# A change to a kernel

A Trainium2 kernel in Tile for eight cores. Each change is traced through the code before it is run; then its result is given, and at the end why.

## The inputs

From the reference program:

~~~python
D_MODEL = 2048
BATCH = 1
SEQ = 512
DEPTH = 1
HEAD_DIM = D_MODEL // 16
N_HEADS_MOBA = 6
N_HEADS_FOX = 6
N_HEADS_MEM = 4
W_MOBA = N_HEADS_MOBA * HEAD_DIM
W_FOX = N_HEADS_FOX * HEAD_DIM
W_MEM = N_HEADS_MEM * HEAD_DIM
MIX_WIDTH = W_MOBA + W_FOX + W_MEM
IN_WIDTH = 4 * W_MOBA + 4 * W_FOX + N_HEADS_FOX + 2 * W_MEM
N_MEM = 256
MOBA_BLOCK = 256
MOBA_TOPK = 3
MOBA_Q_CHUNK = 16
FOX_Q_BLOCK = 128
T5_BUCKETS = 32
T5_MAX_DIST = 128
EPS = 1e-6
NEG = -1e30
kernel_name = "hybrid_moba_fox_memory_parallel_heads"
_drawn_inputs = setup_float32
def setup_float32(seed: int = 0) -> dict:
    key = jax.random.key(0)
    ks = jax.random.split(key, 11)
    f32 = jnp.float32
    x = jax.random.normal(ks[0], (BATCH, SEQ, D_MODEL), f32)
    mem = jax.random.normal(ks[1], (BATCH, N_MEM, D_MODEL), f32)
    w_in = jax.random.normal(ks[2], (DEPTH, D_MODEL, IN_WIDTH), f32) * D_MODEL ** -0.5
    b_forget = 2.0 + 0.5 * jax.random.normal(ks[3], (DEPTH, N_HEADS_FOX), f32)
    w_mem_kv = jax.random.normal(ks[4], (DEPTH, D_MODEL, 2 * W_MEM), f32) * D_MODEL ** -0.5
    w_out = jax.random.normal(ks[5], (DEPTH, MIX_WIDTH, D_MODEL), f32) * MIX_WIDTH ** -0.5
    g_pre = 1.0 + 0.1 * jax.random.normal(ks[6], (DEPTH, D_MODEL), f32)
    g_post = 1.0 + 0.1 * jax.random.normal(ks[7], (DEPTH, D_MODEL), f32)
    g_mem = 1.0 + 0.1 * jax.random.normal(ks[8], (DEPTH, D_MODEL), f32)
    rel_bias = 0.5 * jax.random.normal(ks[9], (N_HEADS_MOBA, T5_BUCKETS), f32)
    return {"x": x, "mem": mem, "w_in": w_in, "b_forget": b_forget, "w_mem_kv": w_mem_kv,
            "w_out": w_out, "g_pre": g_pre, "g_post": g_post, "g_mem": g_mem,
            "rel_bias": rel_bias}
def setup_float32(seed=0):
    import zlib
    import numpy as np
    out = dict(_drawn_inputs(seed))
    spreads = {}
    factors = {'g_mem': 2.897}
    for name, (base, spread) in spreads.items():
        noise = np.random.default_rng([zlib.crc32(name.encode()), seed]).standard_normal(out[name].shape)
        drawn = base * np.exp(spread * noise) if base else spread * noise
        out[name] = jnp.asarray(drawn.astype(out[name].dtype))
    for name, factor in factors.items():
        out[name] = (out[name] * factor).astype(out[name].dtype)
    return out
def setup_inputs():
    return {k: jnp.asarray(v).astype(jnp.bfloat16) for k, v in setup_float32(0).items()}
~~~

## The kernel

This version passes the check below. Lines that stand in the diff are not repeated here, as marked.

~~~python
import math
import numpy as np
import concourse.bass as bass
from concourse import mybir
from concourse.libnrt import PhysicalAddress, get_dma_mask_from_physical, logical_to_physical_core_id
BF16 = mybir.dt.bfloat16
F32 = mybir.dt.float32
ACT = mybir.ActivationFunctionType
ALU = mybir.AluOpType
S, D, DH = 512, 2048, 128
KT = D // 128
NT = S // 128
EPS = 1e-6
BIG = 1e30
SCALE = DH ** -0.5
NKEY = (256, 256, 384, 512)
GROUPS = [list(range(8))]
def input_shard_spec():
    return {}
def _bucket(d):
    n = max(d, 0)
    if n < 16:
        return n
    nf = np.float32(n)
    large = 16 + int(np.float32(np.log(nf / np.float32(16)) / np.float32(math.log(8.0))) * np.float32(16))
    return min(large, 31)
def _constants():
    import ml_dtypes
    bf = ml_dtypes.bfloat16
    ident = np.eye(128, dtype=np.float32)
    tri = np.tril(np.ones((128, 128)))
    maskd = np.where(tri > 0, 0.0, BIG)
    mask = np.zeros((128, 2, 256), np.float32)
    mask[:, 0, :128] = maskd
    mask[:, 0, 128:] = BIG
    mask[:, 1, 128:] = maskd
    selp = np.zeros((128, 2, 32), np.float32)
    for p in range(128):
        selp[p, 0, p % 16] = 1.0
        selp[p, 1, 16 + p % 16] = 1.0
    grp = (np.arange(128)[:, None] % 16 == np.arange(128)[None, :] % 16).astype(np.float32) / D
    ncum = np.zeros((128, 256), np.float32)
    ncum[:, :128] = -np.triu(np.ones((128, 128)))
    ncum[:, 128:] = -1.0
    strip = np.zeros((33, 768), np.float32)
    for m in range(768):
        d = 511 - m
        if d < 0:
# ... lines 49 to 67 stand in the diff
        tc.sbuf_pool(name="const", bufs=1) as const,
        tc.sbuf_pool(name="big", bufs=1) as big,
# ... lines 70 to 81 stand in the diff
        strip_c = const.tile([33, 768], BF16, name="strip_c")
        strip_s = const.tile([6, 768], BF16, name="strip_s")
# ... lines 84 to 97 stand in the diff
        xh = [[big.tile([128, 2, 1024], BF16, name=f"xh{h}{a}") for a in range(2)] for h in range(2)]
        wqa = big.tile([128, 8, 256], BF16, name="wqa")
        wqb = big.tile([128, 8, 256], BF16, name="wqb")
        wk = big.tile([128, KT, 256], BF16, name="wk")
        wv = big.tile([128, KT, 264], BF16, name="wv")
        wg = big.tile([128, KT, 256], BF16, name="wg")
        wo = big.tile([128, 2, D], BF16, name="wo")
        mn = big.tile([128, 2, D], BF16, name="mn")
        mT = big.tile([128, KT, 256], BF16, name="mT")
        hT = [big.tile([128, KT, 256], BF16, name=f"hT{h}") for h in range(2)]
        qT = [big.tile([128, 2, 256], BF16, name=f"qT{h}") for h in range(2)]
        kT = [big.tile([128, 2, 256], BF16, name=f"kT{h}") for h in range(2)]
        vt = [big.tile([128, 256], BF16, name=f"v{t}") for t in range(NT)]
        gate = [big.tile([128, 2, 256], F32, name=f"gate{h}") for h in range(2)]
        yT = [big.tile([128, 2, 128], BF16, name=f"yT{t}") for t in range(NT)]
        nbias = [big.tile([128, 2, NKEY[t]], F32, name=f"nbias{t}") for t in range(NT)]
        recv = [big.tile([128, D], BF16, name=f"recv{t}") for t in range(NT)]
        fin01 = big.tile([128, 8, 2, 256], BF16, name="fin01")
        fin2 = big.tile([128, 8, 256], BF16, name="fin2")
        fin3 = big.tile([128, 8, 256], BF16, name="fin3")
        bias_r = big.tile([128, 2, 640], BF16, name="bias_r")
        carry = big.tile([128, 2], F32, name="carry")
        rstd = [None] * 2
        bc = [big.tile([128, 256], F32, name=f"bc{h}") for h in range(2)]
        bcq = [big.tile([128, 256], F32, name=f"bcq{h}") for h in range(2)]
        def ld(dst, src, **kw):
            nc.sync.dma_start(out=dst, in_=src, **kw)
        def load_x(h, a, parts=1):
            w = 1024 // parts
            for i in range(parts):
                c = a * 1024 + i * w
                ld(xh[h][a][:, :, i * w:(i + 1) * w], x[0, h * 256:(h + 1) * 256, c:c + w].rearrange("(t p) d -> p t d", p=128))
        def cols(src, col, n, k0=0, k1=KT):
            return src[0, k0 * 128:k1 * 128, bass.ds(col, n)].rearrange("(k p) c -> p k c", p=128)
        load_x(0, 0, 2)
        nc.scalar.dma_start(out=ident, in_=id_d[:, :])
        nc.scalar.dma_start(out=grow[0:16, :], in_=g_pre[0, :].rearrange("(k p) -> k p", p=128))
        nc.scalar.dma_start(out=grow[16:32, :], in_=g_mem[0, :].rearrange("(k p) -> k p", p=128))
        nc.scalar.dma_start(out=strip_c[:], in_=strip_d[:, :])
        nc.vector.memset(relw[:], 1.0)
# ... lines 138 to 144 stand in the diff
        nc.gpsimd.memset(vt[3][:], 0.0)
        pid = nc.partition_id()
        i3 = pid % 3
        m2 = pid % 2
        is_mem = (9 - pid) >> 3
        is_fox = (pid + 3) >> 3
        def within(v, hi):
            return nc.s_assert_within(v, 0, hi, skip_runtime_bounds_check_because="sum of role offsets over the eight core indices")
# ... lines 153 to 178 stand in the diff
                for i in range(4):
                    k = a * 8 + kk + i
                    if kk:
                        nc.scalar.activation(out=dstT[:, k, :], in_=pt[:, i, :], func=ACT.Copy, scale=gT[:, g0 + k:g0 + k + 1])
                    else:
                        nc.vector.tensor_scalar(out=dstT[:, k, :], in0=pt[:, i, :], scalar1=gT[:, g0 + k:g0 + k + 1], scalar2=None, op0=ALU.mult)
        def mean_square_part(part, ms, a):
            junk = work.tile([128, 1024], BF16, name="junk", tag="junk", bufs=1)
# ... lines 187 to 213 stand in the diff
        def proj_scaled(w, src, bc, dst):
# ... lines 215 to 239 stand in the diff
                    nc.tensor.matmul(s[:, 256:n], lhsT=q, rhs=kT[1][:, h, :n - 256], start=True, stop=True, skip_group_check=True)
                sb = soft.tile([128, 512], F32, name="sb", tag="sb", bufs=2)
                nm = stat.tile([128, 1], F32, name="nm", tag="nm")
                nc.vector.tensor_tensor_reduce(out=sb[:, :n], in0=s[:, :n], in1=nbias[t][:, h, :], scale=1.0, scalar=3.0e38, op0=ALU.add, op1=ALU.min, accum_out=nm[:])
                p = soft.tile([128, 512], BF16, name="p", tag="p", bufs=3)
                sm = stat.tile([128, 1], F32, name="sm", tag="sm")
                nc.scalar.activation(out=p[:, :n], in_=sb[:, :n], func=ACT.Exp, bias=nm[:], scale=-1.0, accum_out=sm[:])
                ps.append((p, sm))
            return ps
        def normalise(t, ps):
            n = NKEY[t]
            res = []
            for p, sm in ps:
                rs = stat.tile([128, 1], F32, name="rs", tag="rs")
                nc.vector.reciprocal(rs[:], sm[:])
                pn = soft.tile([128, 512], BF16, name="pn", tag="pn")
                nc.vector.tensor_scalar(out=pn[:, :n], in0=p[:, :n], scalar1=rs[:], scalar2=None, op0=ALU.mult)
                res.append(pn)
            return res
        def p_transpose(t, pns):
# ... lines 260 to 266 stand in the diff
                    nc.scalar.copy(pT[:, h, :jn, :], pt[:, :jn, :])
                else:
                    nc.vector.tensor_copy(pT[:, h, :jn, :], pt[:, :jn, :])
# ... lines 270 to 276 stand in the diff
            nc.vector.scalar_tensor_tensor(out=yT[t][:], in0=o[:], scalar=0.5, in1=gate[t // 2][:, :, (t % 2) * 128:(t % 2 + 1) * 128], op0=ALU.mult, op1=ALU.mult)
# ... lines 278 to 284 stand in the diff
                    nc.scalar.copy(osb[:, c * 512:(c + 1) * 512], ps[:])
                else:
                    nc.vector.tensor_copy(osb[:, c * 512:(c + 1) * 512], ps[:])
# ... lines 288 to 294 stand in the diff
            junk = work.tile([128, 256], BF16, name="junk2", tag="junk2", bufs=1)
            ss = stat.tile([128, 1], F32, name="ss2", tag="ss2")
            nc.scalar.activation(out=junk[:], in_=po[:], func=ACT.Square, accum_out=ss[:])
# ... lines 298 to 304 stand in the diff
                nc.gpsimd.tensor_tensor(out=r2[:], in0=r2[:], in1=nhalf[:, 0:1], op=ALU.pow)
                nc.vector.scalar_tensor_tensor(out=dst, in0=og[:], scalar=r2[:], in1=xres[:, t, :], op0=ALU.mult, op1=ALU.add)
            return finish
        def gather_store(fin, sem, tiles, engines):
            flat = fin[:] if len(tiles) == 1 else fin[:].rearrange("p r a n -> p r (a n)")
            for arm in tc.SwitchCoreId([mybir.EngineType.Pool] + [e.engine for e in engines], n=512):
                rank = arm.logical % 8
                base = arm.logical - rank
                def mask_to_zero(r):
                    here = logical_to_physical_core_id(base + r, arm.node_id_4, trn_type="TRN2")
                    there = logical_to_physical_core_id(base, arm.node_id_4, trn_type="TRN2")
                    return get_dma_mask_from_physical(here, there), PhysicalAddress.from_phys(there, node_id=arm.node_id_4)
                if rank:
                    dma_mask, pa = mask_to_zero(rank)
                    cc.remote_dma(flat[:, rank, :], flat[:, 0, :], remote_sem=sem, pid=pa.pnc, routing_id=pa.rid, dma_engine_mask=dma_mask)
                else:
                    total = sum(bin(mask_to_zero(r)[0]).count("1") for r in range(1, 8))
                    cc.wait_inc(sem, total, acquire=[flat])
                    i = 0
                    for a, t in enumerate(tiles):
                        src = fin[:] if len(tiles) == 1 else fin[:, :, a, :]
                        dst = out[0, t * 128:(t + 1) * 128, :].rearrange("(r h) (c n) -> c h r n", r=8, c=8)
                        for c in range(8):
                            engines[i % len(engines)].dma_start(out=dst[c], in_=src[16 * c:16 * c + 16, :, :])
# ... lines 329 to 337 stand in the diff
                nc.scalar.copy(nbias[2][:, h, :], pb[:, 128:512])
                nc.vector.tensor_copy(nbias[3][:, h, :], pb[:])
        def bias_mem():
            for t in range(NT):
                nc.gpsimd.memset(nbias[t][:, :, 0:256], 0.0)
                if NKEY[t] > 256:
                    nc.gpsimd.memset(nbias[t][:, :, 256:], BIG)
        def fox_nlf(fz):
            az = stat.tile([128, 2, 2], F32, name="az", tag="az")
            nc.vector.tensor_scalar(out=az[:], in0=fz[:], scalar1=-1.0, scalar2=None, op0=ALU.mult)
            nc.vector.tensor_tensor(out=az[:], in0=az[:], in1=fz[:], op=ALU.max)
            nc.scalar.activation(out=az[:], in_=az[:], func=ACT.Exp, scale=-1.0)
            nc.scalar.activation(out=az[:], in_=az[:], func=ACT.Ln, bias=1.0)
            nlf = stat.tile([128, 2, 2], F32, name="nlf", tag="nlf")
# ... lines 352 to 365 stand in the diff
                nc.vector.tensor_copy(carry[:], psc[:, :, 255])
                for a in range(2):
                    for h in range(2):
                        nc.vector.tensor_tensor(out=nbias[a][:, h, :], in0=psc[:, h, :], in1=mask[:, a, :], op=ALU.add)
            else:
                for h in range(2):
                    nc.vector.scalar_tensor_tensor(out=nbias[2][:, h, 256:384], in0=psc[:, h, 0:128], scalar=carry[:, h:h + 1], in1=mask[:, 0, 0:128], op0=ALU.add, op1=ALU.add)
# ... lines 373 to 388 stand in the diff
                strips()
            mean_square_part(xh[0][a], ms, a)
            for k in range(8 * a, 8 * a + 8):
# ... lines 392 to 500 stand in the diff
            gather_store(fin01, cc.sems[4], [0, 1], [nc.sync])
            values(3, pT3)
            out_proj(3)
            reduce_rows(2, fins[2])()
            gather_store(fin2, cc.sems[5], [2], [nc.sync])
            reduce_rows(3, fins[3])()
            gather_store(fin3, cc.sems[6], [3], [nc.sync, nc.scalar])
~~~

## The check

Each version is built for the chip and then run in the instruction-level simulator with its race detector on. The run must end, and the outputs must be finite and agree with the reference within bounds. A version can fail by a data race, a semaphore race, a deadlock, NaN or inf, wrong values, a read of memory that it has not written, or a refusal by the build. The simulator fills memory that was never written with NaN and refuses most reads of bytes that still belong to an earlier tile. Tile gives a tile its slot at its first write; tiles of one tag take their slots in the order in which the code first writes them, while other ready work may be reordered; a deadlock over slots is found when the kernel is built.

## Change 1, to the kernel above

~~~diff
--- before.py
+++ after.py
@@ -49,19 +49,20 @@
             strip[32, m] = BIG
         else:
             strip[_bucket(d), m] = -1.0
-    cb = np.concatenate([ident[::-1], mask.reshape(128, 512), selp.reshape(128, 64)], axis=1).astype(bf)
-    cf = np.concatenate([ident, grp, ncum], axis=1).astype(np.float32)
-    return ident.astype(bf), cb, cf, strip.astype(bf)
+    fox = np.concatenate([mask.reshape(128, 512), ncum], axis=1).astype(bf)
+    return ident.astype(bf), ident[::-1].astype(bf), fox, selp.reshape(128, 64).astype(bf), grp, strip.astype(bf)
 def kernel(tc, ins, outs):
     import contextlib
     nc = tc.nc
     out = outs[0]
     x, mem, w_in, w_kv, w_out = ins["x"], ins["mem"], ins["w_in"], ins["w_mem_kv"], ins["w_out"]
     g_pre, g_post, g_mem, rel_bias, b_forget = ins["g_pre"], ins["g_post"], ins["g_mem"], ins["rel_bias"], ins["b_forget"]
-    id_np, cb_np, cf_np, strip_np = _constants()
+    id_np, flip_np, fox_np, sel_np, grp_np, strip_np = _constants()
     id_d = nc.inline_tensor(id_np, name="id_const")
-    cb_d = nc.inline_tensor(cb_np, name="cb_const")
-    cf_d = nc.inline_tensor(cf_np, name="cf_const")
+    flip_d = nc.inline_tensor(flip_np, name="flip_const")
+    fox_d = nc.inline_tensor(fox_np, name="fox_const")
+    sel_d = nc.inline_tensor(sel_np, name="sel_const")
+    grp_d = nc.inline_tensor(grp_np, name="grp_const")
     strip_d = nc.inline_tensor(strip_np, name="strip_const")
     strip_scratch = nc.dram_tensor("strip_scratch", [6, 768], BF16)
     with (
@@ -70,12 +71,15 @@
         tc.sbuf_pool(name="work", bufs=2) as work,
         tc.sbuf_pool(name="soft", bufs=4) as soft,
         tc.sbuf_pool(name="stat", bufs=4) as stat,
-        tc.psum_pool(name="psA", bufs=3) as psA,
-        tc.psum_pool(name="psS", bufs=2) as psS,
-        tc.psum_pool(name="psT", bufs=2) as psT,
-        tc.psum_pool(name="psM", bufs=1) as psM,
+        tc.psum_pool(name="ps", bufs=1) as psum,
         tc.manual_schedule(),
     ):
+        turn = {"a": 0, "s": 0, "t": 0, "m": 0}
+        banks = {"a": 3, "s": 2, "t": 2, "m": 1}
+        def bank(kind, shape, dtype, name):
+            i = turn[kind] % banks[kind]
+            turn[kind] += 1
+            return psum.tile(shape, dtype, name=name, tag=f"{kind}{i}")
         ident_t = const.tile([128, 128], BF16, name="ident")
         ident = ident_t[:]
         relw = const.tile([33, 6], BF16, name="relw")
@@ -84,14 +88,17 @@
         grow = const.tile([32, 128], BF16, name="grow")
         gT = const.tile([128, 32], F32, name="gT")
         warm = const.tile([128, 512], BF16, name="warm")
-        ones_f = const.tile([128, 128], F32, name="ones_f")
+        ones_b = const.tile([128, 128], BF16, name="ones_b")
         nhalf = const.tile([128, 2], F32, name="nhalf")
-        cf = const.tile([128, 512], F32, name="cf")
-        identf, grpf, ncum = cf[:, 0:128], cf[:, 128:256], cf[:, 256:512]
-        cb = const.tile([128, 128 + 512 + 64], BF16, name="cb")
-        flip = cb[:, 0:128]
-        mask = cb[:, 128:640].rearrange("p (a n) -> p a n", a=2)
-        selp = cb[:, 640:704].rearrange("p (a n) -> p a n", a=2)
+        flip_t = const.tile([128, 128], BF16, name="flip")
+        flip = flip_t[:]
+        fox_t = const.tile([128, 768], BF16, name="fox_c")
+        mask = fox_t[:, 0:512].rearrange("p (a n) -> p a n", a=2)
+        ncum = fox_t[:, 512:768]
+        sel_t = const.tile([128, 64], BF16, name="selp")
+        selp = sel_t[:].rearrange("p (a n) -> p a n", a=2)
+        grp_t = const.tile([128, 128], F32, name="grp")
+        grpf = grp_t[:]
         bfg = const.tile([128, 2], BF16, name="bfg")
         gpost = const.tile([128, 256], BF16, name="gpost")
         xres = const.tile([128, NT, 256], BF16, name="xres")
@@ -138,7 +145,7 @@
         nc.scalar.dma_start(out=relw[0:32, :], in_=rel_bias[:, :].rearrange("o b -> b o"), allow_slow_non_contiguous=True)
         nc.vector.memset(warm[:], 0.0)
         nc.vector.memset(nhalf[:], -0.5)
-        nc.vector.memset(ones_f[:], 1.0)
+        nc.vector.memset(ones_b[:], 1.0)
         nc.scalar.activation(out=gT[:, 0:1], in_=nhalf[:, 0:1], func=ACT.Exp)
         nc.gpsimd.memset(kT[1][:], 0.0)
         nc.gpsimd.memset(vt[2][:], 0.0)
@@ -153,26 +160,24 @@
         qcol = within(i3 * 256 + is_mem * 6150 + is_fox * 3072, 6406)
         gcol = within(i3 * 256 + 2304 + is_mem * 4358 + is_fox * 3072, 6918)
         orow = within(i3 * 256 + is_mem * 1536 + is_fox * 768, 1792)
-        nc.gpsimd.dma_start(out=cf[:], in_=cf_d[:, :])
-        nc.gpsimd.dma_start(out=cb[:], in_=cb_d[:, :])
         nc.gpsimd.dma_start(out=bfg[:], in_=b_forget[0:1, bass.ds(i3 * 2, 2)].broadcast_to([128, 2]), allow_slow_non_contiguous=True)
         ld(wqa[:], cols(w_in, qcol, 256, 0, 8))
         load_x(0, 1)
         ld(wqb[:], cols(w_in, qcol, 256, 8, 16))
-        pw = psM.tile([128, 512], F32, name="pw", tag="m")
+        pw = bank("m", [128, 512], F32, "pw")
         for i in range(7):
             nc.tensor.matmul(pw[:], lhsT=warm[:, 0:128], rhs=warm[:], start=True, stop=True)
-        pg0 = psM.tile([128, 32], BF16, name="pg0", tag="m")
+        pg0 = bank("m", [128, 32], BF16, "pg0")
         nc.tensor.transpose(pg0[:], grow[:], ident[0:32, 0:32])
         nc.vector.tensor_copy(gT[:], pg0[:])
         def strips():
             for c in range(2):
-                pstrip = psS.tile([6, 512], F32, name="pstrip", tag="s")
+                pstrip = bank("s", [6, 512], F32, "pstrip")
                 nc.tensor.matmul(pstrip[:, :384], lhsT=relw[:], rhs=strip_c[:, c * 384:(c + 1) * 384], start=True, stop=True)
                 nc.vector.tensor_copy(strip_s[:, c * 384:(c + 1) * 384], pstrip[:, :384])
         def transpose_part(src, dstT, g0, a):
             for kk in range(0, 8, 4):
-                pt = psT.tile([128, 4, 256], BF16, name="pt", tag="pt")
+                pt = bank("t", [128, 4, 256], BF16, "pt")
                 for i in range(4):
                     for t in range(2):
                         nc.tensor.transpose(pt[:, i, t * 128:(t + 1) * 128], src[:, t, (kk + i) * 128:(kk + i + 1) * 128], ident)
@@ -187,27 +192,38 @@
             nc.scalar.activation(out=junk[:], in_=part[:, 0, :], func=ACT.Square, scale=D ** -0.5, accum_out=ms[:, a, 0:1])
             junk = work.tile([128, 1024], BF16, name="junkv", tag="junkv", bufs=1)
             nc.vector.tensor_tensor_reduce(out=junk[:], in0=part[:, 1, :], in1=part[:, 1, :], scale=1.0 / D, scalar=0.0, op0=ALU.mult, op1=ALU.add, accum_out=ms[:, a, 1:2])
-        def make_rstd(ms, name):
-            rstd = big.tile([128, 2], F32, name=f"rstd_{name}")
+        def make_rstd(ms, name, rstd=None):
+            if rstd is None:
+                rstd = big.tile([128, 2], F32, name=f"rstd_{name}")
             nc.gpsimd.tensor_tensor(out=rstd[:], in0=ms[:, 0, :], in1=ms[:, 1, :], op=ALU.add)
             nc.gpsimd.tensor_scalar(out=rstd[:], in0=rstd[:], scalar1=EPS, scalar2=None, op0=ALU.add)
             nc.gpsimd.tensor_tensor(out=rstd[:], in0=rstd[:], in1=nhalf[:], op=ALU.pow)
             return rstd
-        def make_bc(rstd, bc):
-            dg = work.tile([128, 256], F32, name="dg", tag="dg", bufs=1)
-            for t in range(2):
-                nc.vector.tensor_scalar(out=dg[:, t * 128:(t + 1) * 128], in0=identf, scalar1=rstd[:, t:t + 1], scalar2=None, op0=ALU.mult)
-            ps = psM.tile([128, 256], F32, name="psbc", tag="m")
-            nc.tensor.matmul(ps[:], lhsT=ones_f[:], rhs=dg[:], start=True, stop=True)
+        def split2(src, shape, name):
+            hi = stat.tile(shape, BF16, name=f"{name}_hi", tag=f"{name}_hi")
+            nc.vector.tensor_copy(hi[:], src)
+            lo = stat.tile(shape, F32, name=f"{name}_lo", tag=f"{name}_lo")
+            nc.vector.tensor_tensor(out=lo[:], in0=src, in1=hi[:], op=ALU.subtract)
+            hf = stat.tile(shape, F32, name=f"{name}_hf", tag=f"{name}_hf")
+            nc.vector.tensor_copy(hf[:], hi[:])
+            return hf, lo
+        def diag(rstd):
+            dg = work.tile([128, 2, 256], BF16, name="dg", tag="dg")
+            for i, part in enumerate(split2(rstd[:], [128, 2], "rs2")):
+                for t in range(2):
+                    nc.vector.tensor_scalar(out=dg[:, i, t * 128:(t + 1) * 128], in0=ident, scalar1=part[:, t:t + 1], scalar2=None, op0=ALU.mult)
+            return dg
+        def make_bc(dg, bc):
+            ps = bank("m", [128, 256], F32, "psbc")
+            for i in range(2):
+                nc.tensor.matmul(ps[:], lhsT=ones_b[:], rhs=dg[:, i, :], start=i == 0, stop=i == 1)
             nc.vector.tensor_copy(bc[:], ps[:])
-        def both(ap):
-            return ap[:].rearrange("p (o n) -> p o n", o=1).broadcast_to([128, 2, 256])
         def wslice(w, k, h):
             if w is None:
                 w, k = (wqa, k) if k < 8 else (wqb, k - 8)
             return w[:, k, h * 128:(h + 1) * 128]
         def proj_head(w, src, h):
-            ps = psA.tile([128, 256], F32, name="pproj", tag="psA")
+            ps = bank("a", [128, 256], F32, "pproj")
             for k in range(KT):
                 nc.tensor.matmul(ps[:], lhsT=wslice(w, k, h), rhs=src[:, k, :], start=k == 0, stop=k == KT - 1)
             return ps
@@ -215,25 +231,29 @@
             for h in range(2):
                 ps = proj_head(w, src, h)
                 nc.vector.tensor_tensor(out=dst[:, h, :], in0=ps[:], in1=bc[:], op=ALU.mult)
-        def proj_v(src, t, rstd, dst, forget=None):
+        def proj_v(src, rstd, dst, forget=None):
             n = 256 if forget is None else 258
-            ps = psA.tile([128, 512], F32, name="pvv", tag="psA")
-            for k in range(KT):
-                nc.tensor.matmul(ps[:, :n], lhsT=src[:, k, t * 128:(t + 1) * 128], rhs=wv[:, k, 0:n], start=k == 0, stop=k == KT - 1)
-            if forget is not None:
-                nc.vector.scalar_tensor_tensor(out=forget[:, :, t], in0=ps[:, 256:258], scalar=rstd[:, t:t + 1], in1=bfg[:], op0=ALU.mult, op1=ALU.add)
-            nc.scalar.activation(out=dst[:], in_=ps[:, :256], func=ACT.Copy, scale=rstd[:, t:t + 1])
+            ps = [bank("a", [128, 512], F32, "pvv"), bank("s", [128, 512], F32, "pvv")]
+            for a in range(2):
+                for t in range(2):
+                    for k in range(8 * a, 8 * a + 8):
+                        nc.tensor.matmul(ps[t][:, :n], lhsT=src[:, k, t * 128:(t + 1) * 128], rhs=wv[:, k, 0:n], start=k == 0, stop=k == KT - 1)
+            for t in range(2):
+                if forget is not None:
+                    nc.vector.scalar_tensor_tensor(out=forget[:, :, t], in0=ps[t][:, 256:258], scalar=rstd[:, t:t + 1], in1=bfg[:], op0=ALU.mult, op1=ALU.add)
+                nc.scalar.activation(out=dst[t][:], in_=ps[t][:, :256], func=ACT.Copy, scale=rstd[:, t:t + 1])
         def gate_evac(hf, h, ps):
             z = work.tile([128, 256], F32, name="z", tag="z")
             nc.vector.tensor_tensor(out=z[:], in0=ps[:], in1=bc[hf][:], op=ALU.mult)
             th = work.tile([128, 256], F32, name="th", tag="th")
             nc.scalar.activation(out=th[:], in_=z[:], func=ACT.Tanh, scale=0.5)
-            nc.vector.scalar_tensor_tensor(out=gate[hf][:, h, :], in0=th[:], scalar=1.0, in1=z[:], op0=ALU.add, op1=ALU.mult)
+            nc.gpsimd.tensor_scalar(out=th[:], in0=th[:], scalar1=1.0, scalar2=None, op0=ALU.add)
+            nc.gpsimd.tensor_tensor(out=gate[hf][:, h, :], in0=th[:], in1=z[:], op=ALU.mult)
         def scores(t):
             n, hf = NKEY[t], t // 2
             ps = []
             for h in range(2):
-                s = psS.tile([128, 512], F32, name="s", tag="s")
+                s = bank("s", [128, 512], F32, "s")
                 q = qT[hf][:, h, (t % 2) * 128:(t % 2 + 1) * 128]
                 nc.tensor.matmul(s[:, :256], lhsT=q, rhs=kT[0][:, h, :], start=True, stop=True)
                 if n > 256:
@@ -260,7 +280,7 @@
             jn = NKEY[t] // 128
             pT = work.tile([128, 2, 4, 128], BF16, name="pT", tag="pT")
             for h in range(2):
-                pt = psT.tile([128, 4, 128], BF16, name="ptp", tag="pt")
+                pt = bank("t", [128, 4, 128], BF16, "ptp")
                 for j in range(jn):
                     nc.tensor.transpose(pt[:, j, :], pns[h][:, j * 128:(j + 1) * 128], ident)
                 if h:
@@ -270,7 +290,7 @@
             return pT
         def values(t, pT):
             jn = NKEY[t] // 128
-            o = psA.tile([128, 2, 128], F32, name="pv", tag="psA")
+            o = bank("a", [128, 2, 128], F32, "pv")
             for h in range(2):
                 for j in range(jn):
                     nc.tensor.matmul(o[:, h, :], lhsT=vt[j][:, h * 128:(h + 1) * 128], rhs=pT[:, h, j, :], start=j == 0, stop=j == jn - 1, skip_group_check=True)
@@ -278,7 +298,7 @@
         def out_proj(t):
             osb = work.tile([128, D], BF16, name="osb", tag="osb")
             for c in range(4):
-                ps = psA.tile([128, 512], F32, name="po", tag="psA")
+                ps = bank("a", [128, 512], F32, "po")
                 for h in range(2):
                     nc.tensor.matmul(ps[:], lhsT=yT[t][:, h, :], rhs=wo[:, h, c * 512:(c + 1) * 512], start=h == 0, stop=h == 1)
                 if c % 2:
@@ -288,7 +308,7 @@
             inc = cc.remote_dma_broadcast_einops(recv[t][:], osb[:], remote_sem=cc.sems[t], rearrange="R (S h) n -> S (R h) n")
             cc.wait_inc(cc.sems[t], inc, acquire=[recv[t][:]])
         def reduce_rows(t, dst):
-            po = psS.tile([128, 256], F32, name="por", tag="s")
+            po = bank("s", [128, 256], F32, "por")
             for o in range(2):
                 for c in range(4):
                     nc.tensor.matmul(po[32 * c:32 * c + 32, :], lhsT=selp[:, o, :], rhs=recv[t][:, (2 * c + o) * 256:(2 * c + o + 1) * 256], start=o == 0, stop=o == 1, skip_group_check=True)
@@ -298,7 +318,7 @@
             og = work.tile([128, 256], F32, name="og", tag="og")
             nc.vector.tensor_tensor(out=og[:], in0=po[:], in1=gpost[:], op=ALU.mult)
             def finish():
-                pg = psM.tile([128, 1], F32, name="pg", tag="m")
+                pg = bank("m", [128, 1], F32, "pg")
                 nc.tensor.matmul(pg[:], lhsT=grpf, rhs=ss[:], start=True, stop=True)
                 r2 = stat.tile([128, 1], F32, name="r2", tag="r2")
                 nc.vector.tensor_scalar(out=r2[:], in0=pg[:], scalar1=EPS, scalar2=None, op0=ALU.add)
@@ -329,9 +349,9 @@
                             i += 1
         def bias_moba():
             for h in range(2):
-                pb = psS.tile([128, 512], F32, name="pb", tag="s")
+                pb = bank("s", [128, 512], F32, "pb")
                 nc.tensor.matmul(pb[:], lhsT=flip, rhs=bias_r[:, h, 0:512], start=True, stop=True)
-                pb0 = psM.tile([128, 256], F32, name="pb0", tag="m")
+                pb0 = bank("m", [128, 256], F32, "pb0")
                 nc.tensor.matmul(pb0[:], lhsT=flip, rhs=bias_r[:, h, 384:640], start=True, stop=True)
                 nc.scalar.copy(nbias[0][:, h, :], pb0[:])
                 nc.scalar.copy(nbias[1][:, h, :], pb[:, 256:512])
@@ -352,14 +372,19 @@
             nc.vector.tensor_scalar(out=nlf[:], in0=fz[:], scalar1=0.0, scalar2=None, op0=ALU.min)
             nc.vector.tensor_tensor(out=nlf[:], in0=az[:], in1=nlf[:], op=ALU.subtract)
             return nlf
-        def fox_bias(hf, nlf):
-            psc = psM.tile([128, 2, 256], F32, name="psc", tag="m")
-            for h in range(2):
-                lhs = [work.tile([128, 128], F32, name="lhs", tag=f"lhs{i}") for i in range(2)]
+        def fox_lhs(nlf):
+            lhs = work.tile([128, 2, 4, 128], BF16, name="lhs", tag="lhs", bufs=1)
+            for i, part in enumerate(split2(nlf[:], [128, 2, 2], "nl2")):
+                for h in range(2):
+                    for t in range(2):
+                        nc.vector.tensor_scalar(out=lhs[:, h, 2 * i + t, :], in0=ones_b[:], scalar1=part[:, h, t:t + 1], scalar2=None, op0=ALU.mult)
+            return lhs
+        def fox_bias(hf, lhs):
+            psc = bank("m", [128, 2, 256], F32, "psc")
+            for h in range(2):
                 for i in range(2):
-                    nc.vector.tensor_scalar(out=lhs[i][:], in0=ones_f[:], scalar1=nlf[:, h, i:i + 1], scalar2=None, op0=ALU.mult)
-                nc.tensor.matmul(psc[:, h, :], lhsT=lhs[0][:], rhs=ncum[:, 0:256], start=True, stop=False, skip_group_check=True)
-                nc.tensor.matmul(psc[:, h, 128:256], lhsT=lhs[1][:], rhs=ncum[:, 0:128], start=False, stop=True, skip_group_check=True)
+                    nc.tensor.matmul(psc[:, h, :], lhsT=lhs[:, h, 2 * i, :], rhs=ncum, start=i == 0, stop=False, skip_group_check=True)
+                    nc.tensor.matmul(psc[:, h, 128:256], lhsT=lhs[:, h, 2 * i + 1, :], rhs=ncum[:, 0:128], start=False, stop=i == 1, skip_group_check=True)
             if hf == 0:
                 nc.scalar.copy(nbias[2][:, :, 0:256], psc[:])
                 nc.scalar.copy(nbias[3][:, :, 0:256], psc[:])
@@ -373,16 +398,16 @@
                     nc.vector.scalar_tensor_tensor(out=nbias[3][:, h, 256:512], in0=psc[:, h, :], scalar=carry[:, h:h + 1], in1=mask[:, 1, :], op0=ALU.add, op1=ALU.add)
         def norm_half(hf, ms):
             rstd[hf] = make_rstd(ms, f"x{hf}")
-        def norm_rows(hf):
-            make_bc(rstd[hf], bc[hf])
+        def norm_rows(hf, dg):
+            make_bc(dg, bc[hf])
             nc.vector.tensor_scalar(out=bcq[hf][:], in0=bc[hf][:], scalar1=-SCALE, scalar2=None, op0=ALU.mult)
         def mean_squares():
             return stat.tile([128, 2, 2], F32, name="msx", tag="msx")
         def scale_q(hf, pq):
-            for h in range(2):
+            for h in (pq if isinstance(pq, dict) else range(2)):
                 nc.vector.tensor_tensor(out=qT[hf][:, h, :], in0=pq[h][:], in1=bcq[hf][:], op=ALU.mult)
         ms = mean_squares()
-        pq = [psA.tile([128, 256], F32, name="pproj", tag="psA") for _ in range(2)]
+        pq = [bank("a", [128, 256], F32, "pproj") for _ in range(2)]
         for a in range(2):
             transpose_part(xh[0][a], hT[0], 0, a)
             if a == 0:
@@ -392,109 +417,125 @@
                 for h in range(2):
                     nc.tensor.matmul(pq[h][:], lhsT=wslice(None, k, h), rhs=hT[0][:, k, :], start=k == 0, stop=k == KT - 1)
         norm_half(0, ms)
+        qraw = [work.tile([128, 256], F32, name=f"qraw{h}", tag=f"qraw{h}", bufs=1) for h in range(2)]
+        for h in range(2):
+            nc.scalar.copy(qraw[h][:], pq[h][:])
+        pq = qraw
+        dg0 = diag(rstd[0])
+        rstd[1] = big.tile([128, 2], F32, name="rstd_x1")
+        def load_halves(w, src, col):
+            for a in range(2):
+                ld(w[:, 8 * a:8 * a + 8, 0:256], cols(src, col, 256, 8 * a, 8 * a + 8))
+        def keys_and_rows(srcT, bck):
+            ms = mean_squares()
+            for h in range(2):
+                ps = proj_head(wk, srcT, h)
+                nc.vector.tensor_tensor(out=kT[0][:, h, :], in0=ps[:], in1=bck[:], op=ALU.mult)
+                transpose_part(xh[1][h], hT[1], 0, h)
+                mean_square_part(xh[1][h], ms, h)
+            make_rstd(ms, None, rstd[1])
         with tc.If(pid < 2) as c1:
             for t in range(2):
                 ld(mn[:, t, :], mem[0, t * 128:(t + 1) * 128, :])
-            ld(wv[:, :, 0:256], cols(w_kv, m2 * 256 + 512, 256))
-            ld(wk[:], cols(w_kv, m2 * 256, 256))
+            load_halves(wv, w_kv, m2 * 256 + 512)
+            load_halves(wk, w_kv, m2 * 256)
+            load_x(1, 0)
+            load_x(1, 1, 2)
             ms_m = mean_squares()
-            norm_rows(0)
+            norm_rows(0, dg0)
             scale_q(0, pq)
             for a in range(2):
                 transpose_part(mn[:, :, a * 1024:(a + 1) * 1024], mT, 16, a)
                 mean_square_part(mn[:, :, a * 1024:(a + 1) * 1024], ms_m, a)
-            rstd_m = make_rstd(ms_m, "m")
+            rstd_m = big.tile([128, 2], F32, name="rstd_m")
+            make_rstd(ms_m, None, rstd_m)
+            dgm = diag(rstd_m)
             bias_mem()
-            for t in range(2):
-                proj_v(mT, t, rstd_m, vt[t])
+            proj_v(mT, rstd_m, vt[0:2])
             bc_m = big.tile([128, 256], F32, name="bc_m")
-            make_bc(rstd_m, bc_m)
-            proj_scaled(wk, mT, bc_m, kT[0])
+            make_bc(dgm, bc_m)
+            keys_and_rows(mT, bc_m)
         with c1.Else():
             with tc.If(pid < 5) as c2:
                 ld(strip_scratch[:, :], strip_s[:])
-                ld(wv[:, :, 0:256], cols(w_in, i3 * 256 + 1536, 256))
+                load_halves(wv, w_in, i3 * 256 + 1536)
                 sap = strip_scratch[bass.ds(i3 * 2, 2), :]
                 ld(bias_r[:], bass.AP(tensor=sap.tensor, offset=sap.offset, ap=[[1, 128], [768, 2], [1, 640]]))
-                ld(wk[:], cols(w_in, i3 * 256 + 768, 256))
-                proj_v(hT[0], 0, rstd[0], vt[0])
-                norm_rows(0)
+                load_halves(wk, w_in, i3 * 256 + 768)
+                ld(flip, flip_d[:, :])
+                load_x(1, 0)
+                load_x(1, 1)
+                proj_v(hT[0], rstd[0], vt[0:2])
+                norm_rows(0, dg0)
                 scale_q(0, pq)
-                proj_v(hT[0], 1, rstd[0], vt[1])
+                keys_and_rows(hT[0], bc[0])
                 bias_moba()
-                proj_scaled(wk, hT[0], bc[0], kT[0])
             with c2.Else():
-                ld(wv[:, :, 0:256], cols(w_in, i3 * 256 + 4608, 256))
                 for a in range(2):
                     ld(wv[:, 8 * a:8 * a + 8, 256:258], cols(w_in, i3 * 2 + 6144, 2, 8 * a, 8 * a + 8), allow_slow_non_contiguous=True)
-                ld(wk[:], cols(w_in, i3 * 256 + 3840, 256))
+                load_halves(wv, w_in, i3 * 256 + 4608)
+                ld(fox_t[:], fox_d[:, :])
+                load_halves(wk, w_in, i3 * 256 + 3840)
+                load_x(1, 0)
+                load_x(1, 1)
                 fz = stat.tile([128, 2, 2], F32, name="fz", tag="fz")
-                proj_v(hT[0], 0, rstd[0], vt[0], fz)
-                norm_rows(0)
+                proj_v(hT[0], rstd[0], vt[0:2], fz)
+                norm_rows(0, dg0)
                 scale_q(0, pq)
-                proj_v(hT[0], 1, rstd[0], vt[1], fz)
-                nlf = fox_nlf(fz)
-                proj_scaled(wk, hT[0], bc[0], kT[0])
-                fox_bias(0, nlf)
+                lhs = fox_lhs(fox_nlf(fz))
+                keys_and_rows(hT[0], bc[0])
+                fox_bias(0, lhs)
         ld(wg[:], cols(w_in, gcol, 256))
-        load_x(1, 0)
-        load_x(1, 1)
         ld(wo[:], w_out[0, bass.ds(orow, 256), :].rearrange("(h p) d -> p h d", p=128))
+        ld(sel_t[:], sel_d[:, :])
+        ld(grpf, grp_d[:, :])
         xr_src = x[0, :, :].rearrange("(t r) (c n) -> c r t n", t=NT, c=8)
         for c in range(8):
             ld(gpost[16 * c:16 * c + 16, :], g_post[0:1, c * 256:(c + 1) * 256].broadcast_to([16, 256]))
             ld(xres[16 * c:16 * c + 16, :, :], xr_src[c, bass.ds(pid * 16, 16), :, :])
         fins = [fin01[:, 0, 0, :], fin01[:, 0, 1, :], fin2[:, 0, :], fin3[:, 0, :]]
         with tc.collective(replica_groups=GROUPS, shared_outs=[r[:] for r in recv] + [fin01[:], fin2[:], fin3[:]], sems=7) as cc:
+            dg1 = diag(rstd[1])
             g = proj_head(wg, hT[0], 0)
             p0 = scores(0)
             gate_evac(0, 0, g)
+            norm_rows(1, dg1)
             g = proj_head(wg, hT[0], 1)
             p0 = normalise(0, p0)
             p1 = scores(1)
             gate_evac(0, 1, g)
+            scale_q(1, {0: proj_head(None, hT[1], 0)})
             p1 = normalise(1, p1)
-            ms = mean_squares()
-            for a in range(2):
-                transpose_part(xh[1][a], hT[1], 0, a)
             pT0 = p_transpose(0, p0)
             pT1 = p_transpose(1, p1)
-            for a in range(2):
-                mean_square_part(xh[1][a], ms, a)
-            norm_half(1, ms)
-            pq = [proj_head(None, hT[1], 0)]
+            scale_q(1, {1: proj_head(None, hT[1], 1)})
             values(0, pT0)
             values(1, pT1)
-            norm_rows(1)
-            pq.append(proj_head(None, hT[1], 1))
-            scale_q(1, pq)
+            g = proj_head(wg, hT[1], 0)
+            gate_evac(1, 0, g)
             out_proj(0)
             out_proj(1)
             with tc.If(pid >= 2) as c1:
                 with tc.If(pid < 5) as c2:
-                    for t in range(2):
-                        proj_v(hT[1], t, rstd[1], vt[2 + t])
+                    proj_v(hT[1], rstd[1], vt[2:4])
                     proj_scaled(wk, hT[1], bc[1], kT[1])
                 with c2.Else():
                     fz = stat.tile([128, 2, 2], F32, name="fz", tag="fz")
-                    for t in range(2):
-                        proj_v(hT[1], t, rstd[1], vt[2 + t], fz)
-                    nlf = fox_nlf(fz)
+                    proj_v(hT[1], rstd[1], vt[2:4], fz)
+                    lhs = fox_lhs(fox_nlf(fz))
                     proj_scaled(wk, hT[1], bc[1], kT[1])
-                    fox_bias(1, nlf)
-            g = proj_head(wg, hT[1], 0)
+                    fox_bias(1, lhs)
+            g = proj_head(wg, hT[1], 1)
             p2 = scores(2)
-            gate_evac(1, 0, g)
-            g = proj_head(wg, hT[1], 1)
-            p2 = normalise(2, p2)
             p3 = scores(3)
             gate_evac(1, 1, g)
             f0 = reduce_rows(0, fins[0])
+            p2 = normalise(2, p2)
+            f1 = reduce_rows(1, fins[1])
             pT2 = p_transpose(2, p2)
             p3 = normalise(3, p3)
-            f1 = reduce_rows(1, fins[1])
+            f0()
             values(2, pT2)
-            f0()
             pT3 = p_transpose(3, p3)
             out_proj(2)
             f1()
~~~

### Trace

1. The diff, hunk by hunk.
- `_constants`: `cb`/`cf` become `flip`, `fox` (mask 512 + ncum 256, bf16), `sel`, `grp`; `identf` goes.
- Pools: four PSUM pools become one, with tags a0-a2, s0-s1, t0-t1, m0 chosen by `bank`.
- Const tiles: `ones_f` F32 becomes `ones_b` bf16; new `flip_t`, `fox_t`, `sel_t`, `grp_t`.
- The gpsimd loads of `cf`/`cb` are removed.
- `make_rstd` takes a tile; `split2`, `diag`, new `make_bc`; `both` removed.
- `proj_v` does both row tiles in one a bank and one s bank.
- `gate_evac` ends on gpsimd.
- Tile calls are renamed in scores, p_transpose, values, out_proj, reduce_rows and bias_moba.
- `fox_lhs` and `fox_bias` use bf16 pairs.
- Main body: `qraw`; the second half's transposes move into the role branches through `keys_and_rows`; constants load per role; the collective section is reordered.

2. PSUM size. The tags are 3+2+2+1 = 8, each with one buffer. The largest tiles are `pt` [128,4,256] bf16 = 2048 B, `pvv` 512 F32 = 2048 B and `psc` 2×256 F32 = 2048 B. Eight banks of 2 KiB fill 16 KiB exactly, which the Trainium skill's PSUM page gives per partition.

3. Strict rotation. Can a bank be taken again while its owner has a later reader on the far side? The initial `pq` takes a0 and a1; `nc.scalar.copy(qraw[h][:], pq[h][:])` ends them before any branch. `strips` takes s0 and s1, ended by its copies. The first `proj_v` (memory role) takes a2 and s0; both are read in its own tail loop. `keys_and_rows` takes an a bank per `h`, read by the next line. In the collective, `g` in one a bank spans `scores` (s banks) and, for the first `g`, only then `gate_evac`; `norm_rows(1, dg1)` takes m0. `g = proj_head(wg, hT[1], 1)` lives across two `scores` calls, which use only s banks. Each s tile is read by the `tensor_tensor_reduce` that follows. No a bank comes round while its owner is still to be read.

4. SBUF space, in bytes per partition. big: xh 16384, wqa+wqb 8192, wk 8192, wv 8448, wg, wo, mn, mT 32768, hT 16384, qT 2048, kT 2048, vt 2048, gate 4096, yT 2048, nbias 11264, recv 16384, fin 16384, bias_r 2560, bc+bcq+bc_m 5120, small tiles 128: 154496. const: about 10080. work: junk and junkv 4096, dg 2048, z and th 4096, pT 4096, osb 8192, junk2 512, og 2048, lhs 2048, qraw 2048: 29184. soft: 4096+3072+4096 = 11264. stat: 15 tags × 4 × 32 = 1920. The total is 206944, against about 208 KiB = 212992 usable on the Trainium skill's SBUF page. It fits by about 6 KB.

5. New constants: who writes them, and before which read? `flip` is read only in `bias_moba`, called only where pid is 2-4; `ld(flip, flip_d[:, :])` stands in that branch. `mask` and `ncum` are read only in `fox_bias`, first and second call under pid >= 5; `ld(fox_t[:], fox_d[:, :])` precedes the first. `selp` and `grpf` are loaded for all cores before the collective, where `reduce_rows` reads them. `ident` is loaded at the top and `ones_b` is memset. No printed use of `identf`, `ones_f`, `cb`, `cf` or `both` is left.

6. Numbers in `make_bc`. `hi` is rstd in bf16 and `lo` the F32 remainder; `diag` writes ident×hf (exact in bf16) and ident×lo (rounded). `start=i == 0, stop=i == 1` sums both into F32. The column sum over 128 partitions gives rstd to about 2^-17. `part` is F32 in both passes, as is each pointer scalar. This closes.

7. `fox_bias`. For h=0: i=0 writes 256 columns with start, then adds 128:256; i=1 adds both again. The lhs index `2 * i + t` matches `2 * i` and `2 * i + 1`. Does the start for h=1 damage h=0? The skill's PSUM page says the flag clears bits, not data, and h=0 has had all four matmuls by then. `ncum` holds 0 and -1, exact in bf16; BIG in `mask` was bf16 before as well.

8. `proj_v` interleaves two groups. They are in different banks, so `start` at k=0 of t=1 leaves t=0's bits alone. k runs 0-7 for t=0 and t=1, then 8-15 for each, stop at 15. Width 258 ≤ 264 and the forget columns 256:258 are loaded in the fox branch.

9. `rstd[1]` and `hT[1]` are now written in branches. All three branches call `keys_and_rows`: h=0 fills hT[1] k 0-7 and ms[:,0,:], h=1 k 8-15 and ms[:,1,:], then `make_rstd(ms, None, rstd[1])`. Each branch loads xh[1] first. `dg1`, `norm_rows(1, dg1)` and then `scale_q(1, {0: ...})` come in that order; dict iteration gives h=0, then h=1. `out_proj(0)` needs none of it.

10. `dg` has two slots: dg0, dgm (memory branch only), dg1. dg0's last reads are `norm_rows(0, dg0)` in the branches, before dg1's first write. `lhs` has one slot; its first use ends in `fox_bias(0, lhs)`, before the second `fox_lhs`.

11. `gate_evac` on gpsimd reads `th` and `z`, both SBUF, and writes SBUF `gate`; there is no PSUM operand. `values(2)` reads gate[1] after both `gate_evac(1, ...)` calls.

12. Tag "p" has `bufs=3`. Now `p2 = scores(2)` and `p3 = scores(3)` both precede `p2 = normalise(2, p2)`: four p tiles, A, B, C, D. D's first write is the ScalarE Exp of scores(3), h=1; it needs A's slot, and A's last read is the VectorE `tensor_scalar` in `normalise(2)`, written later. Is that a cycle? VectorE work between D's reduce and `normalise(2)` is the `z` product of `gate_evac(1, 1, g)` and `og` of `reduce_rows(0)`. `z` needs PE's `g`, already issued, and a slot freed by gate(0,1). `og` needs `po`, whose s bank is freed by VectorE and whose `recv[0]` needs out_proj(0) on all cores, earlier everywhere.
`normalise(2)` needs sm of A (Exp before D) and pn slots, four, released by p_transpose(0) and (1). Neither tanh nor Square behind D on ScalarE feeds any of these. `sb` has two slots, released by Exps before D; `sm` has four. So VectorE can reach A's last read with D held, and D then gets its slot. A cycle would arise only if the build demanded one total order across engines; tiles of one tag keep their order, but other ready work may go ahead. What `tc.manual_schedule()` adds is not printed.

13. The reordered finishes: `f0()` writes fin01[:,0,0,:] and `f1()` fin01[:,0,1,:], both before `gather_store(fin01, ...)`. `og` has two slots, with f0 and f1 done before reduce_rows(2). Semaphore indices 0-3 and 4-6 are untouched.

14. Weighing. No access lacks a writer, the arithmetic holds, and space fits. The riskiest new access is the fourth `p` tile in three slots; it closes because `normalise(2, p2)` depends on nothing behind the held Exp. The forecast is a pass, with a slot deadlock at build as the alternative.

Verdict before the run: it passes the check (chance of passing: 67 in 100).

### Result

The version deadlocked.

~~~text
concourse.bass_interp.DeadlockException: Deadlock detected!
Tile p_1431 (needed by I-1433, InstActivation from kernel.py::266) is waiting for a slot of tag 'p' (without tag= or offset=, a tile's tag is its name) of pool 'soft' (bufs=3); all of that tag's slots are held by p_1404, p_1413, p_1422.
If the tiles on a line above must be live at the same time, raise bufs= for their tag or give some of them another tag.
Core 0, ins I-1437, InstActivation from kernel.py::249 deadlocked waiting for instruction I-1433, InstActivation from kernel.py::266 to start in instruction I-1437
Core 0, ins I-1438, InstTensorScalarPtr from kernel.py::250 deadlocked waiting for instruction I-1437, InstActivation from kernel.py::249 to complete in instruction I-1438
Core 0, ins I-1439, InstTensorTensor from kernel.py::251 deadlocked waiting for instruction I-1438, InstTensorScalarPtr from kernel.py::250 to complete in instruction I-1439
Core 0, ins I-1451, InstActivation from kernel.py::317 deadlocked waiting for instruction I-1437, InstActivation from kernel.py::249 to start in instruction I-1451
Core 0, ins I-1453, InstTensorTensor from kernel.py::319 deadlocked waiting for instruction I-1451, InstActivation from kernel.py::317 to complete in instruction I-1453
Core 0, ins I-1455, InstReciprocal from kernel.py::274 deadlocked waiting for instruction I-1453, InstTensorTensor from kernel.py::319 to start in instruction I-1455
Core 0, ins I-1457, InstTensorScalarPtr from kernel.py::276 deadlocked waiting for instruction I-1455, InstReciprocal from kernel.py::274 to complete in instruction I-1457
Core 0, ins I-1459, InstReciprocal from kernel.py::274 deadlocked waiting for instruction I-1457, InstTensorScalarPtr from kernel.py::276 to start in instruction I-1459
Core 0, ins I-1459, InstReciprocal from kernel.py::274 deadlocked waiting for instruction I-1455, InstReciprocal from kernel.py::274 to start in instruction I-1459
Core 0, ins I-1461, InstTensorScalarPtr from kernels/tile_o
~~~

## Trying a fix

Tag 'p' has three slots. `p2 = scores(2)` and `p3 = scores(3)` write four p tiles before `normalise(2, p2)` reads the first. p_1404, p_1413 and p_1422 hold the slots, so the fourth tile's Exp, I-1433, cannot start. On ScalarE the tanh I-1437 and the Square I-1451 queue behind it. The `og` product I-1453 waits for that Square to complete; both read `po`, one PSUM bank. VectorE keeps code order, so reciprocal I-1455 and the first `pn` product, I-1457, stand behind `og`, and the slot is never released. Step 12 missed this Square-to-`og` wait. The change set it off by moving `normalise(2, p2)` behind scores(3) and `reduce_rows(0, fins[0])`. The message's last line is cut. A fourth slot supplies what is missing and keeps the new order; `sm` already has four.

~~~diff
--- before.py
+++ after.py
@@ -262,5 +262,5 @@
                 nm = stat.tile([128, 1], F32, name="nm", tag="nm")
                 nc.vector.tensor_tensor_reduce(out=sb[:, :n], in0=s[:, :n], in1=nbias[t][:, h, :], scale=1.0, scalar=3.0e38, op0=ALU.add, op1=ALU.min, accum_out=nm[:])
-                p = soft.tile([128, 512], BF16, name="p", tag="p", bufs=3)
+                p = soft.tile([128, 512], BF16, name="p", tag="p", bufs=4)
                 sm = stat.tile([128, 1], F32, name="sm", tag="sm")
                 nc.scalar.activation(out=p[:, :n], in_=sb[:, :n], func=ACT.Exp, bias=nm[:], scale=-1.0, accum_out=sm[:])
~~~

With four slots the fourth Exp takes one without waiting for `normalise(2, p2)`, so tanh, Square, `og` and the reciprocals follow. The earlier p tiles of scores(0) and scores(1) are released before the last four need their slots. The slot adds 1024 bytes per partition: 206944 becomes 207968 of about 212992. The `sb`, `pn`, `pT` and `og` slots are released by earlier work. What remains is a fault later in the run that the deadlock hid. Chance of passing: 83 in 100.

The patched version passed the check.

The run confirms that a fourth `p` slot ends the deadlock and that the extra 1024 bytes per partition fit; it does not show why I-1453 waits for I-1451, and the patched version was not run on a chip. The patch cures the fault for the check. It adds no order and gives up no part of the change, only that space. Calling `normalise(2, p2)` before `scores(3)` again, as the passing kernel did, would also free a slot in time, but would take back that part of the reordering; it was not tried.

## Why change 1 failed

The rule that decides the case comes from the message and the code: a tile's first write waits for a slot, so when all of its tag's slots are held, the reads that release them may not all stand behind that write through any chain of waits and of engine queues that keep code order.

The message gives the wait of the `og` product for the Square, but not its reason. Likely it is that both read `po`, one PSUM bank, on two engines. The Trainium skill's PSUM page counts even two reads there as a collision when they overlap in time in one quadrant.

The passing kernel also had `bufs=3`. It was protected because it called `normalise(2, p2)` before `scores(3)`.

On a chip. The build stops while the instructions are being ordered, so no program exists and nothing reaches a chip.

The trace in hindsight. Step 12 went to the right place and counted the four tiles in three slots, but closed the suspicion with "Neither tanh nor Square behind D on ScalarE feeds any of these". It looked only for data passed on. The Square, `in_=po[:]`, and the product, `in0=po[:]`, pass no data to each other, yet they read one tile from two engines. `f0 = reduce_rows(0, fins[0])` stands before `p2 = normalise(2, p2)`, so VectorE meets that wait before the release. The line of `og` and these calls were all printed.

The conclusion "So VectorE can reach A's last read with D held" falls with it. The claim after that, that a cycle needs "one total order across engines", is also false. Queue order on ScalarE and VectorE, the waits across engines and the wait for the slot were enough. Step 14 repeats the error: `normalise(2, p2)` did depend on work behind the held Exp.

The sum in step 4 recounts to 206944 bytes, with about 5,900 spare, and the passing run of the patched version agrees that the extra slot fits.

To carry over. When a reordering puts a tag's next allocation ahead of the read that frees its oldest slot, follow each engine's queue from the blocked writer to that read. Count two engines' reads of one bank of a PSUM tile as a link as well as the data dependences.
